# A change to a kernel

A Trainium2 kernel in raw Bass. Each change is traced through the code before it is run; then its result is given, and at the end why.

## The inputs

From the reference program:

~~~python
D_MODEL = 1024
BATCH = 1
SEQ = 256
DEPTH = 2
D_MLSTM = D_MODEL
N_MLSTM_HEADS = 4
MLSTM_HEAD_DIM = D_MLSTM // N_MLSTM_HEADS
D_CONV = D_MODEL
N_CONV_GROUPS = 8
D_MIX = D_MLSTM + D_CONV
D_IN_PROJ = 2 * D_MLSTM + 2 * D_CONV
MLSTM_CONV_K = 4
CONFORMER_CONV_K = 31
CHUNK = 128
D_FF = 4 * D_MODEL
N_ADA = 6
EPS = 1e-6
DEPTH_2 = 1
MEM_LEN = 256
RMS_EPS = 1e-6
NEG_INF = -1e30
FORCE = 1e6
POOL_WINDOWS = (2, 4, 8, 16)
POOL_GROUPS = len(POOL_WINDOWS)
POOL_GROUP_DIM = D_MODEL // 8
POOL_WIDTH = POOL_GROUPS * POOL_GROUP_DIM
NSA_HEADS = 16
NSA_KV_HEADS = 4
NSA_GROUP = NSA_HEADS // NSA_KV_HEADS
HEAD_DIM = 64
NSA_WIDTH = NSA_HEADS * HEAD_DIM
KV_WIDTH = NSA_KV_HEADS * HEAD_DIM
CMP_LEN = 32
CMP_STRIDE = 16
SEL_BLOCK = 64
N_SELECT = 16
WINDOW = 512
NSA_Q_BLOCK = 64
X_HEADS = 4
X_HEAD_DIM = 128
X_WIDTH = X_HEADS * X_HEAD_DIM
N_BUCKETS = 32
MAX_DISTANCE = 128
PEER_HEADS = 8
N_KEYS = 128
N_EXPERTS = N_KEYS * N_KEYS
PEER_QDIM = 256
PEER_HALF = PEER_QDIM // 2
def setup_inputs(seed=0):
    out = dict(first_inputs(seed))
    for name, value in second_inputs(seed + 1).items():
        if name != "x":
            out[name + "_2"] = value
    return out
def setup_inputs(seed=0):
    import zlib
    import numpy as np
    out = dict(_drawn_inputs(seed))
    spreads = {}
    factors = {'b_conv_m': 5.224,
     'g_mh': 3.716,
     'b_dw': 3.966,
     'g_cn': 2.967,
     'b_cn': 8.0,
     'pe_k_2': 64.0,
     'g_mem_2': 8.0,
     'g_ffn_2': 5.874,
     'rel_bias_2': 3.061,
     'pool_scale_2': 3.895}
    for name, (base, spread) in spreads.items():
        noise = np.random.default_rng([zlib.crc32(name.encode()), seed]).standard_normal(out[name].shape)
        drawn = base * np.exp(spread * noise) if base else spread * noise
        out[name] = __import__('jax').numpy.asarray(drawn.astype(out[name].dtype))
    for name, factor in factors.items():
        out[name] = (out[name] * factor).astype(out[name].dtype)
    return out
~~~

## The kernel

This version passes the check below. Parts that the changes do not touch are left out, as marked.

~~~python
from contextlib import ExitStack
import concourse.bass as bass
import numpy as np
from concourse import mybir
ALU = mybir.AluOpType
ACT = mybir.ActivationFunctionType
AX = mybir.AxisListType
F32 = mybir.dt.float32
U32 = mybir.dt.uint32
P = 128
T = 256
D = 1024
CT = D // P
DEPTH = 2
H = 4
DH = 256
# ... lines 17 to 29 left out
B_ADA, G_PRE_MIX, G_PRE_MLP, G_POST_MIX, G_POST_MLP = 0, 48, 56, 64, 72
B_CONV_M, G_MH, B_DW, G_CN, B_CN = 80, 88, 96, 104, 112
W_DW, W_CONV = 120, 368
NPC = 400
NH, G, R, HD = 16, 4, 4, 64
N_BUCKETS = 32
CMP_LEN, CMP_STRIDE = 32, 16
NCMP = (T - CMP_LEN) // CMP_STRIDE + 1
# ... lines 38 to 84 left out
def job_columns(a, name, l, j):
# ... lines 86 to 99 left out
    base = name.rstrip("0123456789")
    j = int(name[len(base):])
    if base in ("pool", "qx", "gm"):
        c = {"pool": 0, "qx": QX0, "gm": GM0}[base] + 256 * j
        return a["w_in_2"][0][:, c:c + 256]
    if base in ("memk", "memv"):
        c = 512 * (base == "memv") + 256 * j
        return a["w_mem_kv_2"][0][:, c:c + 256]
    if base in ("pool_out", "x_out"):
# ... lines 109 to 161 left out
def build_program(nc, a, out):
    ctx = ExitStack()
    with ctx:
        def sb(name, shape, dt=F32):
            return ctx.enter_context(nc.sbuf_tensor(name, shape, dt))
        ring = sb("ring", [P, RING, SLOT])
        xT = sb("xT", [P, CT, T])
        hT = sb("hT", [P, CT, T])
        tmp = sb("tmp", [P, CT, T])
        region = sb("region", [P, 32768])
        at = 0
        def cut(n):
            nonlocal at
            at += n
            return region[:, at - n:at]
# ... lines 177 to 208 left out
        bias = [piece(26624, 2048).rearrange("p (h t) -> p h t", h=NH), piece(28672, 4096).rearrange("p (h t) -> p h t", h=NH)]
        blk = tmp[:, :, :].rearrange("p c t -> p (c t)")[:, 0:1920].rearrange("p (m g c i) -> p m g c i", m=2, g=2, i=CMP_LEN)
        win = [tmp[:, 0:4, :], tmp[:, 4:8, :]]
# ... lines 212 to 217 left out
        g_ffn = tmp[:, 4:8, :].rearrange("p c t -> p (c t)")
# ... lines 219 to 224 left out
        cand = tmp[:, 0:2, :]
        g_fin = ring[:, 0, 0:D]
        y_acc, xy_acc, yg_acc, y_sq, yg_sq, xy = (tmp[:, k, :] for k in range(6))
        y_diag, x_diag = tmp[:, 6, :], tmp[:, 7, :]
        wvT = tmp[:, :, :]
        y = hT
        small = sb("small", [P, 3584])
        def small_piece(lo, n, rows=P):
            return small[0:rows, lo:lo + n]
        pc = sb("pc", [P, DEPTH, NPC])
        modc = sb("modc", [P, DEPTH, 48])
        mod_scale = sb("mod_scale", [P, DEPTH, 4, CT])
        mod_sum = sb("mod_sum", [P, DEPTH * ADA_TILES])
# ... lines 238 to 244 stand in the diff
        causal = sb("causal", [P, 2, T])
        wpg = small_piece(1504, 512).rearrange("p (g d) -> p g d", g=4)
        pick = small_piece(2048, 1024).rearrange("p (h q) -> p h q", h=CT)
# ... lines 248 to 257 stand in the diff
        ada_first = region[:, 0:16384].rearrange("p (j m d) -> p j m d", j=PAIRS, d=D)
        zrow = small_piece(3072, 256, H)
        rows = small_piece(1536, 512, H).rearrange("p (s t) -> p s t", s=2)
        rcol = sb("rcol", [P, 2, H])
        wlog = small_piece(0, 512).rearrange("p (s t) -> p s t", s=2)
        sT = small_piece(512, 512).rearrange("p (s t) -> p s t", s=2)
        en_b = small_piece(1024, 256)
        den = small_piece(1280, 256)
        pc2 = sb("pc2", [P, 20])
        pe_T = sb("pe_T", [P, 2, CMP_LEN])
        wgn = small_piece(0, 384).rearrange("p (k n) -> p k n", k=CT)
        bgate = small_piece(448, 96).rearrange("p (s n) -> p s n", s=2)
        has = sb("has", [P, 1])
        cmpc = small_piece(384, 60).rearrange("p (m g c) -> p m g c", m=2, g=2)
        cmp_rows = small_piece(3072, 256, 2 * NCMP)
        vc = small_piece(544, 256, NCMP).rearrange("p (g e) -> p g e", g=2)
        pcmp = small_piece(800, 120).rearrange("p (b r c) -> p b r c", b=2, r=R)
        pcmpT = small_piece(920, 512, NCMP).rearrange("p (r t) -> p r t", r=R)
        stat = small_piece(1432, 72).rearrange("p (b n m r) -> p b n m r", b=2, n=3, m=3)
        rc = piece(21504, 1024).rearrange("p (g t) -> p g t", g=4)
        mstat = sb("mstat", [P, 2, 2])
        warm = sb("warm", [P, 1])
        top_v = small_piece(0, 64).rearrange("p (c k) -> p c k", k=TOPK)
        top_i = small_piece(256, 64).bitcast(U32).rearrange("p (c k) -> p c k", k=TOPK)
        top_f = small_piece(512, 64).rearrange("p (c k) -> p c k", k=TOPK)
        best = small_piece(768, 32).rearrange("p (c k) -> p c k", k=TOPK)
        pos = small_piece(896, 32).bitcast(U32).rearrange("p (c k) -> p c k", k=TOPK)
        half = small_piece(1024, 64).bitcast(U32).rearrange("p (c k) -> p c k", c=2)
        half_f = small_piece(1280, 64).rearrange("p (c k) -> p c k", c=2)
        part = small_piece(1536, 64).rearrange("p (c k) -> p c k", c=2)
        ids = small_piece(1792, 256).bitcast(U32)
        gate = small_piece(2048, 256).rearrange("p (u k) -> p u k", k=TOPK)
        gsum = sb("gsum", [P, 2 * PH])
        dots = small_piece(2304, 256).rearrange("p (u k) -> p u k", k=TOPK)
        wgt = small_piece(2560, 256).rearrange("p (u k) -> p u k", k=TOPK)
        iota16 = sb("iota16", [P, TOPK])
        bias_dram = nc.dram_tensor("bias_dram", (P, NH, 512), F32, kind="Internal").ap()
        pj = [ctx.enter_context(nc.psum_tensor(f"pj{i}", [P, 2, T], F32)) for i in range(2)]
        st = ctx.enter_context(nc.psum_tensor("st", [P, CT, T], F32))
        ms = [ctx.enter_context(nc.psum_tensor(f"ms{i}", [P, 2, T], F32)) for i in range(2)]
        sems = {}
        def sem(name):
            if name not in sems:
                sems[name] = ctx.enter_context(nc.semaphore(name))
            return sems[name]
        ring_full = [sem(f"ring_full{i}") for i in range(RING)]
        jobs = weight_jobs()
        job_at = {j: n for n, j in enumerate(jobs)}
        full_at = []
        for n, j in enumerate(jobs):
# ... lines 308 to 315 left out
        for (g, s), names in zip(UNITS, FILL):
            for k, name in enumerate(names):
# ... lines 318 to 331 left out
        def _(sp):
            sp.dma_start(c_act, a["c"].partition_broadcast(P)).then_inc(sem("c_in"), 16)
            n = 0
            for what in EARLY:
                if what == "x":
                    sp.dma_start(xT[:, :, :], a["x_cols"]).then_inc(sem("x_in"), 16)
                elif what == "cols":
                    sp.dma_start(pc[:, :, :], a["cols"]).then_inc(sem("params_in"), 16)
                elif what == "ring":
                    sp.dma_start(ring[:, n, :], a["ring_w"][n]).then_inc(ring_full[n], 16)
                    n += 1
                else:
                    j = int(what[3:])
                    sp.dma_start(ada_first[:, j], a["ada_first"][j]).then_inc(sem(f"ada_first{j}"), 16)
            sp.dma_start(pc2[:, :], a["cols2"]).then_inc(sem("params2_in"), 16)
            sp.dma_start(pe_T[:, :, :], a["pe_cols"]).then_inc(sem("params2_in"), 16)
            def load_layer(l):
                if l:
                    sp.wait_ge(sem("head_done"), H * l)
                sp.dma_start(wqkv[:, :, :, :], a["wqkv"][l]).then_inc(sem("wqkv_in"), 16)
                sp.dma_start(wg[:, :, :], a["wg"][l]).then_inc(sem("wg_in"), 16)
                if l:
                    sp.wait_ge(sem("x_spread"), 2 * l)
# ... lines 355 to 361 stand in the diff
                    sp.dma_start(ring[:, n % RING, :], a["ring_w"][n]).then_inc(ring_full[n % RING], 16)
                if name == "w_in" and j == 3:
                    load_layer(l)
            sp.wait_ge(sem("slot_used"), len(jobs))
            sp.dma_start(g_fin, a["g_final_2"].partition_broadcast(P)).then_inc(sem("g_fin_in"), 16)
            sp.wait_ge(sem("u_used"), SLOTS)
            for n, (s, lo, hi) in enumerate(((0, 0, D), (1, 0, 512), (1, 512, D))):
                sp.wait_ge(sem("out_ready"), n + 1)
                sp.dma_start(out[0, P * s:P * s + P, lo:hi], h_tok[:, s, lo:hi]).then_inc(sem("out_done"), 16)
            sp.wait_ge(sem("out_done"), 48)
        @block.gpsimd
        def _(pool):
            nc.gpsimd.memset(ident[:, :], 0.0).then_inc(sem("pool_c"), 1)
# ... lines 375 to 380 stand in the diff
            nc.gpsimd.memset(zrow[:, :], 0.0).then_inc(sem("pool_c"), 1)
            pool.wait_ge(sem("pool_c"), 4)
            nc.gpsimd.affine_select(out=ident[:, :], in_=ident[:, :], compare_op=ALU.not_equal, fill=1.0, base=0,
# ... lines 384 to 393 stand in the diff
                                    pattern=[[0, 1]], channel_multiplier=1)
            nc.gpsimd.iota(iota16[:, :], pattern=[[1, TOPK]], base=0, channel_multiplier=0,
                           allow_small_or_imprecise_dtypes=True).then_inc(sem("pool_c"), 1)
            pool.wait_ge(sem(f"ada_first{PAIRS - 1}"), 16)
            for n in range((DEPTH * ADA_TILES - ADA_FIRST) // 2):
# ... lines 399 to 412 left out
            for s in range(2):
                n = P * (s + 1)
                src = bass.AP(tensor=bias_dram.tensor, offset=255 - P * s, ap=[[NH * 512 - 1, P], [512, NH], [1, n]])
                pool.dma_start(bias[s], src).then_inc(sem("toeplitz_in"), 16)
# ... lines 417 to 447 left out
        def _(pe):
# ... lines 449 to 464 left out
            def column_sums(tiles, at):
                for k, src in enumerate(tiles):
                    for s in range(2):
                        i = nc.tensor.matmul(ms[0][:, 0, at + 2 * k + s:at + 2 * k + s + WIDE], src[:, P * s:P * s + P], ones[:, 0:WIDE], start=True, stop=True)
# ... lines 469 to 505 left out
            pe.wait_ge(sem("consts"), 1)
            for c in range(CT):
                pe.wait_ge(sem("x_squared"), c + 1)
                i = nc.tensor.matmul(ms[1][:, 0, :], ones[:, :], tmp[:, c, :], start=(c == 0), stop=(c == CT - 1))
            i.then_inc(sem("x_summed"), 1)
            for s in range(2):
                for c in range(CT):
                    i = nc.tensor.matmul(ms[0][:, 0, CT * s + c:CT * s + c + WIDE], tmp[:, c, P * s:P * s + P], ones[:, 0:WIDE], start=True, stop=True)
            i.then_inc(sem("x_summed"), 1)
            def wide_tile(job, m, b):
                w = ring_slot(job).rearrange("p (k n) -> p k n", n=256)
                for k in range(CT):
                    i = nc.tensor.matmul(b[:, m, :], w[:, k, P * m:P * m + P], hT[:, k, :], start=(k == 0), stop=(k == CT - 1))
                if m == 1:
                    i.then_inc(sem("slot_used"), 1)
            def wide(name, l, js, first_wait=None):
                if first_wait is not None:
                    banks = [take_bank(), take_bank()]
                    ws = [ring_slot((name, l, j)).rearrange("p (k n) -> p k n", n=256) for j in js[:2]]
                    for k in range(CT):
                        pe.wait_ge(sem("h_ready"), first_wait + k + 1)
                        for w, b in zip(ws, banks):
                            for m in range(2):
                                i = nc.tensor.matmul(b[:, m, :], w[:, k, P * m:P * m + P], hT[:, k, :], start=(k == 0 and m == 0), stop=(k == CT - 1 and m == 1))
# ... lines 530 to 536 left out
            def wide_first(js):
                banks = [take_bank(), take_bank()]
                def step(n, k):
                    w = ring_slot(("w_in", 0, js[n])).rearrange("p (k n) -> p k n", n=256)
                    for m in range(2):
                        i = nc.tensor.matmul(banks[n][:, m, :], w[:, k, P * m:P * m + P], hT[:, k, :], start=(k == 0 and m == 0), stop=(k == CT - 1 and m == 1))
# ... lines 543 to 551 left out
            for l in range(DEPTH):
# ... lines 553 to 556 left out
                    wide("w_in", l, W_IN_ORDER[:10], 16 * l)
                def fold_gates(c):
                    if c == 0:
                        pe.wait_ge(sem("wg_in"), 48 * (l + 1))
# ... lines 561 to 567 stand in the diff
                drained = bank
                pe.wait_ge(sem("wqkv_in"), 16 * (l + 1))
                def heads_of(m, src, ready=None):
                    for h in range(H):
# ... lines 572 to 574 left out
                        for e in range(2):
                            for d in range(2):
                                i = nc.tensor.matmul(b[:, e, :], wqkv[:, m, 2 * h + d, P * e:P * e + P], src[:, 2 * h + d, :],
# ... lines 578 to 590 left out
                for n, j in enumerate(W_IN_ORDER[10:12]):
# ... lines 592 to 595 left out
                        fold_gates(4 * n + 2 * m + 1)
                if l:
                    wide_tile(("w_in", l, 4), 0, st[:, 0:2, :])
                heads_of(0, xc, "xc_ready")
# ... lines 600 to 616 stand in the diff
                    b = take_bank()
                    for n in range(2):
                        mem_half("memk1", n, b)
                else:
# ... lines 621 to 623 left out
                for s in range(2):
                    i = nc.tensor.transpose(ms[0][:, 0, H * s:H * s + H], lrow[:, 2, P * s:P * s + P], ident[0:H, 0:H])
                i.then_inc(sem("r_turned"), 1)
                for h in range(H):
                    hn = l * H + h
                    if h == 0:
# ... lines 630 to 636 stand in the diff
                        for d in range(2):
                            i = nc.tensor.matmul(ms[1][:, s, t0:T], kT[:, 2 * h + d, P * s:P * s + P], qT[:, 2 * h + d, t0:T],
                                                 start=(d == 0), stop=(d == 1))
                    i.then_inc(sem("scores_made"), 1)
# ... lines 641 to 649 left out
                    for e in range(2):
                        for s in range(2):
                            i = nc.tensor.matmul(st[:, 6 + e, P * s:T], vtok[:, s, DH * h + P * e:DH * h + P * e + P], sT[:, s, P * s:T],
# ... lines 653 to 656 left out
                for h in range(H):
                    if h == 3:
                        keep_awake(ms[1][:, 0, :], 2)
                    pe.wait_ge(sem("head_done"), l * H + h + 1)
# ... lines 661 to 670 stand in the diff
                    i = nc.tensor.matmul(st[:, 4 + c, :], ones[:, :], U[:, 16 + c, :], start=True, stop=True)
                    if c % 2:
                        i.then_inc(sem("gn_summed"), 1)
# ... lines 674 to 677 left out
                for h in range(H):
                    i = nc.tensor.matmul(st[:, h, :], pick[:, h, :], vwide[:, :], start=True, stop=True)
# ... lines 680 to 698 left out
                    i = nc.tensor.matmul(st[:, c - 4, :], ones[:, :], U[:, 16 + c, :], start=True, stop=True)
                    if c % 2:
                        i.then_inc(sem("gn_summed"), 1)
# ... lines 702 to 708 stand in the diff
                out_half(2, begun[2], 0)
                pe.wait_ge(sem("var_inverse"), 2 * l + 2)
                for c in range(CT):
                    i = nc.tensor.matmul(st[:, c, :], pick[:, c, :], vwide[:, :], start=True, stop=True)
# ... lines 713 to 724 left out
                for j in range(16):
                    w = ring_slot(("w_ff2", l, j)).rearrange("p (k n) -> p k n", n=P)
                    if l == 0 and j == 12:
                        pe.wait_ge(sem("mem_scaled"), 1)
                        for c in range(CT):
                            for s in range(2):
                                i = nc.tensor.transpose(st[:, c, P * s:P * s + P], memtok[:, s, P * c:P * c + P], ident[:, :])
# ... lines 732 to 747 left out
            def columns(name, src, by="proj_drained", k_tiles=CT, tiles=(0, 1), last=True):
                w = second_slot(name).rearrange("p (k n) -> p k n", k=k_tiles)
                b = take_bank(by)
                for n, m in enumerate(tiles):
                    for k in range(k_tiles):
                        i = nc.tensor.matmul(b[:, n, :], w[:, k, P * m:P * m + P], src[:, k, :], start=(k == 0), stop=(k == k_tiles - 1))
# ... lines 754 to 757 left out
            def tokens(name, src):
                w = second_slot(name).rearrange("p (k n) -> p k n", k=CT)
                b = take_bank()
                for n in range(2):
                    for k in range(CT):
                        i = nc.tensor.matmul(b[:, n, :], src[:, k, P * n:P * n + P], w[:, k, :], start=(k == 0), stop=(k == CT - 1))
                i.then_inc(sem("slot_used"), 1)
            firsts = [(second_slot(name).rearrange("p (k n) -> p k n", k=CT), take_bank()) for name in ("kcmp", "vcmp")]
            for k in range(CT):
                pe.wait_ge(sem("h_ready"), 4 * CT + k + 1)
                for w, b in firsts:
                    for m in range(2):
                        i = nc.tensor.matmul(b[:, m, :], w[:, k, P * m:P * m + P], hT[:, k, :], start=(k == 0 and m == 0), stop=(k == CT - 1 and m == 1))
                    if k == CT - 1:
                        i.then_inc(sem("slot_used"), 1)
            for j in range(4):
                w = second_slot(f"q{j}").rearrange("p (k r n) -> p k r n", k=CT, r=2)
                b = take_bank()
                for r in range(2):
                    for k in range(CT):
                        i = nc.tensor.matmul(b[:, r, :], w[:, k, r, :], hT[:, k, :], start=(k == 0), stop=(k == CT - 1))
                i.then_inc(sem("slot_used"), 1)
            columns("ksel", hT)
            tokens("vsel", hT)
            columns("kwin", hT)
            tokens("vwin", hT)
# ... lines 784 to 792 left out
            for m in range(2):
                for k in range(CT):
                    i = nc.tensor.matmul(pair[0][:, m, :], w[:, k, P * m:P * m + P], hT[:, k, :], start=(k == 0), stop=(k == CT - 1))
                    if m and k == CT - 1:
                        i.then_inc(sem("slot_used"), 1)
                    i = nc.tensor.matmul(pair[1][:, 0, 48 * m:48 * m + 48], hT[:, k, P * m:P * m + P], wgn[:, k, :], start=(k == 0), stop=(k == CT - 1))
                if m == 0:
                    pe.wait_ge(sem("cmp_kept"), 1)
                    for n in range(2):
                        t = nc.tensor.transpose(ms[1][:, 0, 32 * n:32 * n + 2 * NCMP], cmp_rows[:, P * n:P * n + P], ident[0:2 * NCMP, 0:2 * NCMP])
# ... lines 803 to 873 left out
            def fill(name):
# ... lines 875 to 986 left out
        def _(act):
            steps = 0
            def link(i):
                nonlocal steps
                steps += 1
                i.then_inc(sem("act_step"), 1)
                act.wait_ge(sem("act_step"), steps)
# ... lines 994 to 997 left out
            def std_x():
# ... lines 999 to 1001 left out
                nc.scalar.activation(x_inv, x_pos, ACT.Sqrt, bias=eps_col[:, 0:1], scale=1.0 / D).then_inc(sem("x_std"), 1)
            def norm_pair(n):
                act.wait_ge(sem("sums_kept"), n + 1)
                nc.scalar.activation(y_inv, y_sum, ACT.Sqrt, bias=eps_col[:, 0:1], scale=1.0 / D).then_inc(sem("y_std"), 1)
                act.wait_ge(sem("y_inv_ready"), n + 1)
                for s in range(2):
                    i = nc.scalar.activation(y_diag[:, P * s:P * s + P], ident[:, :], ACT.Copy, scale=y_inv[:, s:s + 1])
# ... lines 1009 to 1013 left out
            for c in range(CT):
                nc.scalar.activation(tmp[:, c, :], xT[:, c, :], ACT.Square).then_inc(sem("x_squared"), 1)
            act.wait_ge(sem("consts"), 1)
            nc.scalar.activation(gsum[:, 0:1], eps_col[:, :], ACT.Sqrt)
            act.wait_ge(sem("x_summed"), 1)
            nc.scalar.activation(x_rstd, ms[1][:, 0, :], ACT.Sqrt, bias=eps_col[:, 0:1], scale=1.0 / D).then_inc(sem("x_std"), 1)
# ... lines 1020 to 1032 left out
            def finish_h(l, shift):
                nonlocal h_tiles
                for c in range(CT):
                    h_tiles += 1
                    act.wait_ge(sem("h_scaled"), h_tiles)
                    nc.scalar.activation(hT[:, c, :], hT[:, c, :], ACT.Identity, bias=modc[:, l, shift + c:shift + c + 1]).then_inc(sem("h_ready"), 1)
            def drain_y(l, which, c, job, other=None):
# ... lines 1040 to 1042 left out
                src = (other or pj[bank % 2])[:, 0, :]
                nc.scalar.activation(y[:, c, :], src, ACT.Copy, scale=mod_scale[:, l, which, c:c + 1]).then_inc(sem("y_kept"), 1)
                if c > 1:
                    act.wait_ge(sem("y_summed"), CT * n + c)
                nc.scalar.activation(y_sq if c else y_acc, src, ACT.Square).then_inc(sem("proj_drained"), 1)
# ... lines 1048 to 1056 left out
            for l in range(DEPTH):
                finish_h(l, 0)
                if l == 0:
                    nc.scalar.activation(gsum[:, 0:1], eps_col[:, :], ACT.Sigmoid)
# ... lines 1061 to 1067 left out
                for h in range(H):
                    act.wait_ge(sem("conv_m_ready"), H * l + h + 1)
                    nc.scalar.activation(xc[:, 2 * h:2 * h + 2, :], xc[:, 2 * h:2 * h + 2, :], ACT.Silu).then_inc(sem("xc_ready"), 1)
                    if h == 1:
                        drain_u(l, W_IN_ORDER[11:12])
                        act.wait_ge(sem("wvg_made"), l + 1)
                        nc.scalar.copy(wvg, ms[0][:, 0, 0:64]).then_inc(sem("wvg_kept"), 1)
                    if h:
                        drain(qT[:, 2 * h - 2:2 * h, :], ACT.Copy)
                drain(qT[:, 6:8, :], ACT.Copy)
# ... lines 1078 to 1084 stand in the diff
                link(nc.scalar.activation(fgr[:, 1, :], fgr[:, 0, :], ACT.Abs))
                link(nc.scalar.activation(fgr[:, 1, :], fgr[:, 1, :], ACT.Exp, scale=-1.0))
                nc.scalar.activation(fgr[:, 2, :], fgr[:, 1, :], ACT.Ln, bias=ones[0:H, 0:1]).then_inc(sem("softplus"), 1)
                drain_u(l, [4], st[:, 0:2, :] if l else None)
                act.wait_ge(sem("m_ready"), l + 1)
                nc.scalar.activation(rows[:, 1, :], lrow[:, 1, :], ACT.Exp, scale=-1.0).then_inc(sem("rows_ready"), 1)
# ... lines 1091 to 1094 left out
                for h in range(H):
# ... lines 1096 to 1103 left out
                    if h < 3:
                        drain_u(l, [5 + h])
                        nc.scalar.activation(gsum[:, 0:1], eps_col[:, :], ACT.Exp)
                for h in range(H):
# ... lines 1108 to 1121 stand in the diff
                    nc.scalar.activation(U[:, 16 + c, :], U[:, 16 + c, :], ACT.Silu, bias=pc[:, l, B_CN + c:B_CN + c + 1],
                                         scale=pc[:, l, G_CN + c:G_CN + c + 1]).then_inc(sem("mix_ready"), 1)
                for c in range(CT):
                    if c == 0:
# ... lines 1126 to 1138 left out
                for c in range(CT):
                    drain_y(l, 3, c, ("w_ff2", l, 2 * c + 1))
                    if l == 0 and c == 3:
# ... lines 1142 to 1144 left out
                        nc.scalar.activation(mstat[:, 1, :], mstat[:, 0, :], ACT.Sqrt, bias=eps_col[:, 0:1], scale=1.0 / D).then_inc(sem("mem_std"), 1)
                    if l == 0 and c == 5:
                        act.wait_ge(sem("mem_turned"), 1)
                        act.wait_ge(sem("params2_in"), 32)
                        for m in range(CT):
                            i = nc.scalar.activation(memT[:, m, :], st[:, m, :], ACT.Copy, scale=pc2[:, G_MEM2 + m:G_MEM2 + m + 1])
# ... lines 1151 to 1155 left out
            def drain2(dst, name, func=ACT.Copy, shape=None):
                nonlocal bank
                act.wait_ge(sem("slot_used"), job_at[(name, 2, 0)] + 1)
                src = pj[bank_of()][:, :, :]
                if shape:
                    src = src.rearrange("p a t -> p (a t)")
                bank += 1
                return nc.scalar.activation(dst, src, func).then_inc(sem("proj_drained"), 1)
# ... lines 1164 to 1191 left out
            def keep_fill(name):
# ... lines 1193 to 1196 left out
                elif name == "mix":
                    for m in range(2):
                        act.wait_ge(sem("mixed"), m + 1)
                        for k in range(2):
                            c = 2 * m + k
                            i = nc.scalar.activation(poolT[:, c, :], pj[bank_of()][:, k, :], ACT.Copy, scale=pc2[:, POOL_SC2 + c:POOL_SC2 + c + 1])
# ... lines 1203 to 1288 left out
            def diagonals(g):
                first, size = GROUPS[g]
                act.wait_ge(sem("wgt_ready"), g + 1)
                for m in range(first, first + size):
# ... lines 1293 to 1295 left out
                    nc.scalar.activation(diag[:, m % NDIAG, :], ident[:, :], ACT.Copy, scale=wgt[:, u, k:k + 1]).then_inc(sem("diag_ready"), 1)
            for s in range(2):
                act.wait_ge(sem("acc_made"), s + 1)
                link(nc.scalar.activation(h_tok[:, s, :], acc[:, s, :], ACT.Square, accum_out=mstat[:, 0, s:s + 1]))
                nc.scalar.activation(mstat[:, 1, s:s + 1], mstat[:, 0, s:s + 1], ACT.Sqrt, bias=eps_col[:, 0:1], scale=1.0 / D).then_inc(sem("row_std"), 1)
                if s:
                    gate_exp(0)
                for hf in range(2):
                    act.wait_ge(sem("tok_turned"), 2 * s + hf + 1)
                    nc.scalar.copy(hT[:, 4 * hf:4 * hf + 4, P * s:P * s + P], pj[bank_of()][:, :, :].rearrange("p a t -> p (a t)").rearrange("p (c t) -> p c t", t=P)).then_inc(sem("hp_ready"), 1)
# ... lines 1306 to 1319 left out
            def final_std(s):
                act.wait_ge(sem("v_used"), (2 * PH - 1 + s) * TOPK)
                link(nc.scalar.activation(h_tok[:, s, :], acc[:, s, :], ACT.Square, accum_out=mstat[:, 0, s:s + 1]))
                nc.scalar.activation(mstat[:, 1, s:s + 1], mstat[:, 0, s:s + 1], ACT.Sqrt, bias=eps_col[:, 0:1], scale=1.0 / D).then_inc(sem("row_std"), 1)
# ... lines 1324 to 1346 left out
            nc.scalar.activation(mstat[:, 1, 1:2], mstat[:, 0, 1:2], ACT.Sqrt, bias=mstat[:, 1, 0:1], scale=1.0 / D).then_inc(sem("row_std"), 1)
        @block.vector
        def _(dve):
# ... lines 1350 to 1356 left out
            def link(i):
                dve.wait_ge(sem("dve_step"), count(i))
# ... lines 1359 to 1425 left out
            def tap(l, dst, src, taps, w, bias, back, tiles, signal=None):
                for c in tiles:
                    wc = col(l, w, (taps - 1 - back) * CT + c)
                    if back == 0:
                        i = nc.vector.tensor_scalar(dst[:, c, :], src[:, c, :], wc, col(l, bias, c), ALU.mult, ALU.add)
                    else:
                        dve.wait_ge(sem("dve_step"), last[c])
                        i = nc.vector.scalar_tensor_tensor(dst[:, c, back:T], src[:, c, 0:T - back], wc, dst[:, c, back:T], ALU.mult, ALU.add)
# ... lines 1434 to 1449 left out
            def ada_tile(w, at=None):
                nonlocal ada_at
                at = ada_at if at is None else at
                nc.vector.tensor_tensor_reduce(w, w, c_act, 1.0, 0.0, ALU.mult, ALU.add, mod_sum[:, at:at + 1]).then_inc(sem("ada_used"), 1)
# ... lines 1454 to 1458 left out
            def first_h(c):
# ... lines 1460 to 1462 left out
                nc.vector.scalar_tensor_tensor(hT[:, c, :], xT[:, c, :], mod_scale[:, 0, 0, c:c + 1], x_rstd, ALU.mult, ALU.mult).then_inc(sem("h_scaled"), 1)
# ... lines 1464 to 1475 left out
            def modulation(l, first, last_col, kinds):
                dve.wait_ge(sem("ada_used"), ADA_TILES * l + last_col)
                link(nc.vector.tensor_tensor(modc[:, l, first:last_col], mod_sum[:, ADA_TILES * l + first:ADA_TILES * l + last_col], pc[:, l, B_ADA + first:B_ADA + last_col], ALU.add))
                for n in kinds:
                    src, g, one = ((8, G_PRE_MIX, 1.0), (32, G_PRE_MLP, 1.0), (16, G_POST_MIX, 0.0), (40, G_POST_MLP, 0.0))[n]
                    i = nc.vector.scalar_tensor_tensor(mod_scale[:, l, n, :], modc[:, l, src:src + 8], one, pc[:, l, g:g + 8], ALU.add, ALU.mult)
# ... lines 1482 to 1494 left out
                first_h(c)
            dve.wait_ge(sem("x_summed"), 2)
            invs += 1
            link_to(nc.vector.tensor_reduce(x_sum, ms[0][:, 0, 0:2 * CT].rearrange("p (s c) -> p s c", c=CT), AX.X, ALU.add), "x_sum_kept", invs)
            dve.wait_ge(sem("consts"), 1)
            dve.sem_inc(sem("mod_kept"), 1)
            dve.wait_ge(sem("pool_c"), 6)
            for l in range(DEPTH):
                long_conv(l, 0)
                long_conv(l, 1)
                long_conv(l, 2)
                short_conv(l)
                long_conv(l, 3)
                if l == 0:
                    ada_chunks(2)
# ... lines 1510 to 1516 stand in the diff
                dve.wait_ge(sem("rcol_kept"), l + 1)
                for h in range(H):
                    hn = l * H + h
# ... lines 1520 to 1525 left out
                    for s in range(2):
                        i = nc.vector.scalar_tensor_tensor(sT[:, s, P * s:T], ms[1][:, s, P * s:T], DH ** -0.5, wlog[:, s, P * s:T], ALU.mult, ALU.mult)
# ... lines 1528 to 1535 left out
                    nc.vector.tensor_tensor(tmp[:, 2 * h:2 * h + 2, :], st[:, 6:8, :], den[:, :].unsqueeze(1).broadcast_to([P, 2, T]), ALU.mult).then_inc(sem("head_done"), 1)
                if l == 0:
                    modulation(0, 16, 24, (2,))
                for h in range(H):
                    dve.wait_ge(sem("hm_summed"), H * l + (2 if h < 2 else 4))
                    for e in range(2):
                        i = nc.vector.scalar_tensor_tensor(tmp[:, 2 * h + e, :], st[:, h, :], -1.0 / DH, tmp[:, 2 * h + e, :], ALU.mult, ALU.add)
                    i.then_inc(sem("hm_centred"), 1)
                dve.wait_ge(sem("var_std"), 2 * l + 1)
                nc.vector.reciprocal(vrow, vrow).then_inc(sem("var_inverse"), 1)
                dve.wait_ge(sem("hm_spread"), l + 1)
                def times_z(b):
                    dve.wait_ge(sem("dve_step"), scaled[b])
                    nc.vector.tensor_tensor(U[:, 8 + 2 * b:10 + 2 * b, :], tmp[:, 2 * b:2 * b + 2, :], U[:, 8 + 2 * b:10 + 2 * b, :],
                                            ALU.mult).then_inc(sem("mlstm_ready"), 1)
                scaled = []
                for b in range(4):
                    for c in (2 * b, 2 * b + 1):
                        i = nc.vector.scalar_tensor_tensor(tmp[:, c, :], tmp[:, c, :], col(l, G_MH, c), st[:, c // 2, :], ALU.mult, ALU.mult)
# ... lines 1555 to 1563 left out
                dve.wait_ge(sem("var_std"), 2 * l + 2)
                nc.vector.reciprocal(vrow, vrow).then_inc(sem("var_inverse"), 1)
# ... lines 1566 to 1586 left out
            for m in range(2):
                for g in range(2):
                    for hf in range(2):
                        src = cmpT[:, m, g, 16 * hf:16 * hf + 16 * NCMP].rearrange("p (c i) -> p c i", i=16)
                        i = nc.vector.tensor_tensor(blk[:, m, g, :, 16 * hf:16 * hf + 16], src,
# ... lines 1592 to 1597 left out
            def merge(job, tiles, branch, how):
# ... lines 1599 to 1601 left out
                src = pj[b][:, :, :]
                g = gm[:, CT * branch + tiles:CT * branch + tiles + 2, :]
                dst = merged[:, tiles:tiles + 2, :]
                if how == "first":
                    i = nc.vector.tensor_tensor(dst, src, g, ALU.mult)
                    return i.then_inc(sem("merge_drained"), 1)
                link(nc.vector.tensor_tensor(g, src, g, ALU.mult))
# ... lines 1609 to 1652 left out
            def pool_windows():
# ... lines 1654 to 1656 left out
                src = poolT
                for k in range(4):
# ... lines 1659 to 1661 left out
                    src = dst
# ... lines 1663 to 1803 left out
~~~

## The check

Each version is built for the chip and then run in the instruction-level simulator with its race detector on. The run must end, and the outputs must be finite and agree with the reference within bounds. A version can fail by a data race, a semaphore race, a deadlock, NaN or inf, wrong values, a read of memory that it has not written, or a refusal by the build. The simulator fills memory that was never written with NaN and refuses most reads of bytes that still belong to an earlier tile. The race detector takes semaphore waits and drains, with what follows from them, as order. Queue order serves between TensorE's matmuls and transposes, except in the row-tile case below; on another engine it does not order a compute instruction's write after an earlier compute instruction's read, whatever the distance. It also counts as data races, when nothing orders them, two engines on one PSUM bank and 32-partition quadrant, reads included; two matmuls from different row tiles of one tiling mode into one bank and quadrant; and two Pool instructions in which different Q7 cores both read or both write the same 16 partitions, the cores being counted from each operand's start partition. A wait on an engine's compute instruction covers its earlier compute instructions. Most reads of SBUF or PSUM bytes last written under another tensor's name are refused, padding included.

## Change 1, to the kernel above

~~~diff
--- before.py
+++ after.py
@@ -238,7 +238,7 @@
         wg = sb("wg", [P, 6, H * 2 * H])
         wvg = small_piece(1024, 2 * H * 2 * H)
         x_rstd = small_piece(512, T)
-        bg = sb("bg", [2 * H, 1])
+        bg = sb("bg", [64, 1])
         ident = sb("ident", [P, P])
         ones = sb("ones", [P, P])
         eps_col = sb("eps_col", [P, 1])
@@ -248,10 +248,11 @@
         sums = sb("sums", [P, 16])
         x_sum, y_sum, xy_sum, yg_sum = (sums[:, 2 * k:2 * k + 2] for k in range(4))
         y_inv, x_inv, t_sum, x_pos = (sums[:, 2 * k:2 * k + 2] for k in range(4, 8))
-        gates = small_piece(3328, 256, 2 * H)
+        gates = small_piece(3328, 256, 64)
         vwide = sb("vwide", [P, T])
-        vrow = vwide[0:CT, :]
+        vrow = vwide[0:64, :]
         to_row = sb("to_row", [P, CT, CT])
+        fold = to_row[0:64, CT - 1, :]
         grow = wqkv.rearrange("p m c e -> p (m c e)")[0:H, 0:7 * T].rearrange("p (n t) -> p n t", t=T)
         fgr = grow[:, 0:3, :]
         lrow = grow[:, 3:7, :]
@@ -355,7 +356,7 @@
                 else:
                     sp.wait_ge(sem("x_summed"), 2)
                 sp.dma_start(wvT, a["wvT"][l].rearrange("p (c d) -> p c d", d=DH)).then_inc(sem("wg_in"), 16)
-                sp.dma_start(bg[:, :], a["b_gates"][l].rearrange("(g o) -> g o", o=1)).then_inc(sem("wg_in"), 16)
+                sp.dma_start(bg[0:2 * H, :], a["b_gates"][l].rearrange("(g o) -> g o", o=1)).then_inc(sem("wg_in"), 16)
             for n, (name, l, j) in enumerate(jobs):
                 if n >= RING:
                     sp.wait_ge(sem("slot_used"), n - RING + 1)
@@ -375,6 +376,7 @@
             nc.gpsimd.memset(causal[:, :, :], 0.0).then_inc(sem("pool_c"), 1)
             nc.gpsimd.memset(pick[:, :, :], 0.0).then_inc(sem("pool_c"), 1)
             nc.gpsimd.memset(to_row[:, :, :], 0.0)
+            nc.gpsimd.memset(bg[:, :], 0.0)
             nc.gpsimd.memset(ones[:, :], 1.0)
             nc.gpsimd.memset(vwide[:, :], 0.0)
             nc.gpsimd.memset(eps_col[:, :], EPS)
@@ -384,10 +386,16 @@
                                     pattern=[[-1, P]], channel_multiplier=1)
             nc.gpsimd.affine_select(out=causal[:, :, :], in_=causal[:, :, :], compare_op=ALU.is_ge, fill=NEG, base=0,
                                     pattern=[[-P, 2], [1, T]], channel_multiplier=-1)
-            nc.gpsimd.affine_select(out=to_row[:, :, :], in_=to_row[:, :, :], compare_op=ALU.not_equal, fill=1.0, base=0,
-                                    pattern=[[1, CT], [-1, CT]], channel_multiplier=0)
-            nc.gpsimd.affine_select(out=pick[:, :, :], in_=pick[:, :, :], compare_op=ALU.not_equal, fill=1.0, base=0,
-                                    pattern=[[-1, CT], [0, P]], channel_multiplier=1).then_inc(sem("consts"), 1)
+            nc.gpsimd.affine_select(out=to_row[:, 0:CT - 1, :], in_=to_row[:, 0:CT - 1, :], compare_op=ALU.not_equal, fill=1.0, base=0,
+                                    pattern=[[1, CT - 1], [-1, CT]], channel_multiplier=0)
+            for at in (0, 16, 40, 56):
+                nc.gpsimd.affine_select(out=fold[:, :], in_=fold[:, :], compare_op=ALU.not_equal, fill=1.0, base=-at,
+                                        pattern=[[-1, 2 * H]], channel_multiplier=1)
+            for q in range(2):
+                own = pick[:, :, :].rearrange("p (r q) t -> p q r t", q=2)[:, q]
+                i = nc.gpsimd.affine_select(out=own, in_=own, compare_op=ALU.not_equal, fill=1.0, base=-32 * q,
+                                            pattern=[[-1, CT // 2], [0, P]], channel_multiplier=1)
+            i.then_inc(sem("consts"), 1)
             nc.gpsimd.memset(has[:, :], 1.0).then_inc(sem("pool_c"), 1)
             pool.wait_ge(sem("pool_c"), 5)
             nc.gpsimd.affine_select(out=has[:, :], in_=has[:, :], compare_op=ALU.is_ge, fill=0.0, base=-(CMP_LEN - 1),
@@ -561,7 +569,7 @@
                         pe.wait_ge(sem("x_sum_kept"), 1)
                     h, d = divmod(c, 2)
                     for e in range(2):
-                        i = nc.tensor.matmul(ms[0][:, 0, 8 * c:8 * c + 8], wvT[:, 2 * h + e, P * d:P * d + P], wg[:, 4 + e, 8 * h:8 * h + 8],
+                        i = nc.tensor.matmul(ms[0][:, 0, 32 * d + 8 * h:32 * d + 8 * h + 8], wvT[:, 2 * h + e, P * d:P * d + P], wg[:, 4 + e, 8 * h:8 * h + 8],
                                              start=(e == 0), stop=(e == 1))
                     if c == 2 * H - 1:
                         i.then_inc(sem("wvg_made"), 1)
@@ -600,17 +608,18 @@
                 heads_of(1, xc)
                 pe.wait_ge(sem("proj_drained"), bank)
                 pe.wait_ge(sem("wvg_kept"), l + 1)
-                n = 0
                 for m, src in enumerate((U, qT, kT)):
                     for e in range(2):
                         for h in range(H):
-                            c = 2 * h + e
-                            w = wg[:, 2 * (m - 1) + e, 8 * h:8 * h + 8] if m else wvg[:, 8 * c:8 * c + 8]
-                            i = nc.tensor.matmul(ms[0][0:2 * H, 0, :], w, src[:, c, :], start=(n == 0), stop=(n == 23))
-                            n += 1
+                            w = wg[:, 2 * (m - 1) + e, :] if m else wvg[:, 32 * e:32 * e + 32]
+                            q = h % 2
+                            i = nc.tensor.matmul(ms[0][32 * q:32 * q + 32, 0, :], w, src[:, 2 * h + e, :],
+                                                 start=(m == 0 and e == 0 and h < 2), stop=(m == 2 and e == 1 and h >= 2))
                 i.then_inc(sem("gates_made"), 1)
                 pe.wait_ge(sem("gates_kept"), l + 1)
-                nc.tensor.matmul(ms[0][0:H, 1, :], ident[0:2 * H, H:2 * H], gates[:, :], start=True, stop=True).then_inc(sem("fg_moved"), 1)
+                for n in (1, 0):
+                    i = nc.tensor.matmul(ms[0][0:H, n, :], fold[:, H * n:H * n + H], gates[:, :], start=True, stop=True)
+                i.then_inc(sem("fg_moved"), 1)
                 if l:
                     take_bank(other=True)
                     wide_tile(("w_in", l, 4), 1, st[:, 0:2, :])
@@ -630,7 +639,7 @@
                         pe.wait_ge(sem("rcol_kept"), l + 1)
                     else:
                         pe.wait_ge(sem("head_done"), hn)
-                    nc.tensor.matmul(ms[0][:, :, :].rearrange("p a t -> p (a t)"), pick[0:H, h, :],
+                    nc.tensor.matmul(ms[0][:, :, :].rearrange("p a t -> p (a t)"), pick[0:H, 2 * h, :],
                                      rows[:, :, :].rearrange("p a t -> p (a t)"), start=True, stop=True).then_inc(sem("rows_spread"), 1)
                     for s in range(2):
                         t0 = P * s
@@ -661,10 +670,16 @@
                     for e in range(2):
                         i = nc.tensor.matmul(st[:, h, :], ones[:, :], tmp[:, 2 * h + e, :], start=(e == 0), stop=(e == 1))
                     i.then_inc(sem("hm_summed"), 1)
-                for c in range(CT):
-                    if c % 2 == 0:
-                        pe.wait_ge(sem("hm_squared"), H * l + c // 2 + 1)
-                    i = nc.tensor.matmul(ms[0][0:CT, 0, :], to_row[:, c // 2, :], hT[:, c, :], start=(c == 0), stop=(c == CT - 1))
+                def to_rows(r):
+                    return to_row[:, :, :].rearrange("p r c -> p (r c)")[:, CT * r:CT * r + 32]
+                for r in range(H // 2):
+                    for e in range(2):
+                        for q in range(2):
+                            h = 2 * r + q
+                            if e == 0:
+                                pe.wait_ge(sem("hm_squared"), H * l + h + 1)
+                            i = nc.tensor.matmul(ms[0][32 * q:32 * q + 32, 0, :], to_rows(r), hT[:, 2 * h + e, :],
+                                                 start=(r == 0 and e == 0), stop=(r == H // 2 - 1 and e == 1))
                 i.then_inc(sem("var_made"), 1)
                 pe.wait_ge(sem("conv_ready"), 4 * (l + 1))
                 for c in range(4):
@@ -702,7 +717,8 @@
                 for c in range(CT):
                     if c % 2 == 0:
                         pe.wait_ge(sem("gn_squared"), 4 * l + c // 2 + 1)
-                    i = nc.tensor.matmul(ms[0][0:CT, 0, :], to_row[:, c, :], tmp[:, c, :], start=(c == 0), stop=(c == CT - 1))
+                    q = c % 2
+                    i = nc.tensor.matmul(ms[0][32 * q:32 * q + 32, 0, :], to_rows(c // 2), tmp[:, c, :], start=(c < 2), stop=(c >= CT - 2))
                 i.then_inc(sem("var_made"), 1)
                 take_bank(other=True)
                 begun.append(ms[1])
@@ -1078,7 +1094,7 @@
                 for h in range(H):
                     drain(kT[:, 2 * h:2 * h + 2, :], ACT.Copy)
                 act.wait_ge(sem("gates_made"), l + 1)
-                nc.scalar.activation(gates[:, :], ms[0][0:2 * H, 0, :], ACT.Identity, bias=bg[:, 0:1]).then_inc(sem("gates_kept"), 1)
+                nc.scalar.activation(gates[:, :], ms[0][0:64, 0, :], ACT.Identity, bias=bg[:, 0:1]).then_inc(sem("gates_kept"), 1)
                 act.wait_ge(sem("qkv_made"), 12 * (l + 1))
                 act.wait_ge(sem("fg_moved"), l + 1)
                 link(nc.scalar.activation(fgr[:, 0, :], ms[0][0:H, 1, :], ACT.Copy))
@@ -1108,14 +1124,14 @@
                     act.wait_ge(sem("hm_centred"), H * l + h + 1)
                     nc.scalar.activation(hT[:, 2 * h:2 * h + 2, :], tmp[:, 2 * h:2 * h + 2, :], ACT.Square).then_inc(sem("hm_squared"), 1)
                 act.wait_ge(sem("var_made"), 2 * l + 1)
-                nc.scalar.activation(vrow, ms[0][0:CT, 0, :], ACT.Sqrt, bias=eps_col[0:CT, 0:1], scale=1.0 / DH).then_inc(sem("var_std"), 1)
+                nc.scalar.activation(vrow, ms[0][0:64, 0, :], ACT.Sqrt, bias=eps_col[0:64, 0:1], scale=1.0 / DH).then_inc(sem("var_std"), 1)
                 if l:
                     drain(vx[:, :, 0:256], ACT.Copy, job=("memv0", 2, 0))
                 for b in range(4):
                     act.wait_ge(sem("gn_centred"), 4 * l + b + 1)
                     nc.scalar.activation(tmp[:, 2 * b:2 * b + 2, :], U[:, 16 + 2 * b:18 + 2 * b, :], ACT.Square).then_inc(sem("gn_squared"), 1)
                 act.wait_ge(sem("var_made"), 2 * l + 2)
-                nc.scalar.activation(vrow, ms[0][0:CT, 0, :], ACT.Sqrt, bias=eps_col[0:CT, 0:1], scale=1.0 / P).then_inc(sem("var_std"), 1)
+                nc.scalar.activation(vrow, ms[0][0:64, 0, :], ACT.Sqrt, bias=eps_col[0:64, 0:1], scale=1.0 / P).then_inc(sem("var_std"), 1)
                 for c in range(CT):
                     if c % 2 == 0:
                         act.wait_ge(sem("gn_scaled"), 4 * l + c // 2 + 1)
@@ -1510,7 +1526,7 @@
                 dve.wait_ge(sem("softplus"), l + 1)
                 link(nc.vector.scalar_tensor_tensor(lrow[:, 0, :], fgr[:, 0, :], 0.0, fgr[:, 2, :], ALU.min, ALU.subtract))
                 link(nc.vector.tensor_tensor_scan(lrow[:, 3, :], lrow[:, 0, :], zrow[:, :], 0.0, ALU.add, ALU.add))
-                link(nc.vector.tensor_tensor(lrow[:, 2, :], gates[0:H, :], lrow[:, 3, :], ALU.subtract))
+                link(nc.vector.tensor_tensor(lrow[:, 2, :], ms[0][0:H, 0, :], lrow[:, 3, :], ALU.subtract))
                 link(nc.vector.tensor_tensor_scan(lrow[:, 0, :], lrow[:, 2, :], zrow[:, :], 0.0, ALU.max, ALU.add))
                 nc.vector.tensor_scalar(rows[:, 0, :], lrow[:, 0, :], -1.0, None, ALU.mult)
                 nc.vector.tensor_tensor(lrow[:, 1, :], lrow[:, 3, :], lrow[:, 0, :], ALU.add).then_inc(sem("m_ready"), 1)
~~~

### Trace

**1. The hunks, in order.**
- `bg` grows from [8,1] to [64,1].
- `gates` gets 64 rows at `small` columns 3328 to 3584. `vrow` becomes `vwide[0:64]`. `fold` names `to_row[0:64, 7, :]`.
- The `bg` DMA now fills rows 0:8 only, and Pool gains a memset of `bg`.
- Pool's `to_row` select covers rows 0 to 6. Four selects build `fold`, two build `pick`, and the last increments `consts`.
- `fold_gates` writes columns 32d+8h of `ms[0]`.
- The gate matmuls write 32 rows at partition 0 or 32 of `ms[0]`, and two fold matmuls follow.
- The row spread uses `pick[0:H, 2*h, :]`.
- Both variance sums go to two column tiles through `to_rows`.
- ACT reads 64 partitions for `gates` and for both `vrow` writes.
- DVE reads `ms[0][0:H, 0, :]` in place of `gates[0:H]`.

**2. `bg`: is the memset ordered before the DMA?** For l=0 SP waits `x_summed` >= 2. PE increments that after `pe.wait_ge(sem("consts"), 1)`, and `consts` sits on a Pool instruction later than the memset. The chain orders the two writes. The 64-row read as ACT bias finds zeros in rows 8 to 63 and the DMA's data in rows 0 to 7, which PE waited for with `wg_in` >= 48 before the `gates_made` that ACT waits on.

**3. Pool: the selects after the memsets.** The printed `pool_c` increments before the wait are ident, causal, pick and zrow, which makes 4. The `to_row` and `bg` memsets precede zrow in the queue, so `pool.wait_ge(sem("pool_c"), 4)` covers them. The `to_row[:, 0:7]` select touches other bytes than `fold`. The two `pick` selects take alternate rows 2r and 2r+1, so they are disjoint from each other.

**4. Pool: the four `fold` selects.** The lines are `for at in (0, 16, 40, 56): nc.gpsimd.affine_select(out=fold[:, :], in_=fold[:, :], ...)`, with no increment and no wait inside the loop.
- Trip at=0 reads and writes partitions 0:64, columns 56:64 of `to_row`, placing ones at p = c.
- Trip at=16 reads the same bytes that the first trip writes, and writes the bytes that the first trip reads.
- Trips 40 and 56 do the same again.

Does anything order trip 2 after trip 1? The only candidate is Pool's queue. The check accepts queue order between TensorE's matmuls and transposes, except in the row-tile case, and states that on another engine it does not order a write after an earlier read. The Trainium skill, in its GPSIMD Engine Reference, says that completion gates whatever waits on the semaphore and does not hold back the next Pool instruction. All four operands start at partition 0, so each core meets only its own 16 partitions and the rule about different cores is not what is broken. The write-after-read between trips remains, and no wait or drain lies in the loop. The first `consts` wait comes after all four. The kernel puts a wait between the `has` memset and its in-place select: `pool.wait_ge(sem("pool_c"), 5)`. Here none exists. This is an unordered conflict on `fold`, on every schedule, and it arises during the constants' set-up.

**5. `pick` contents.** The expression is p - 32q - r, so `pick[32q+r, 2r+q, :]` is 1. For h=3 that is partition 33; for c=7, partition 35. In the row spread, `pick[0:H, 2*h]` has q=0 and r=h, so partition h is chosen; h=3 uses index 6, within 8. Correct.

**6. Variance sums.** `to_rows(r)` is flat columns 8r to 8r+31. Ones stand at columns r, r+9, r+18 and r+27. For r=3 the last flat column is 55, so `fold` (56 to 63) is not touched. Partition 32q+r receives the sum of head 2r+q, which is what `pick` selects. The extra partitions hold finite nonnegative sums, or zero, to which eps is added before Sqrt, so the reciprocal stays finite. Rows 64 to 127 of `vwide` stay zero from its memset. Starts are set once per quadrant (r=0, e=0, or c<2). The Trainium skill's PSUM page makes groups in different quadrants of one bank independent, so the second start does not clear the first group's bits. Sound.

**7. Gate matmuls.** New `w` is `wg[:, 2 * (m - 1) + e, :]`, all 32 columns, with no dependence on h. The output rows are 32q to 32q+31 with q = h % 2.
- First trip: m=0, e=0, h=0 starts quadrant 0, so row 8k+g holds W_k applied to src of head 0, for every k.
- h=1 starts quadrant 1.
- h=2 has start false and writes quadrant 0 again, so row 8k+g becomes W_k applied to (src0 + src2).
- Last trip: m=2, e=1, h=3 adds to quadrant 1.

Do separate heads land on separate rows? They do not, since the moving operands of heads 0 and 2 both add into all 32 rows.

**8. What `fold` then takes.** The offsets 0, 16, 40 and 56 choose blocks 0 and 2 of quadrant 0 and blocks 1 and 3 of quadrant 1. Row block 0 holds W_0·src0 + W_0·src2, and block 2 holds W_2·src0 + W_2·src2. The old code formed only W_h·src_h, by slicing `8 * h:8 * h + 8`. The cross terms W_0·src2, W_2·src0, W_1·src3 and W_3·src1 survive into the input and forget gates. For m=0 `wvg[:, 32*e:32*e+32]` has the same per-head columns and the same error. The bias in rows 0 to 7 is counted once, correctly. The values are finite and wrong in both layers.

**9. The moved DVE read.** `ms[0][0:H, 0, :]` is written by the n=0 fold matmul, which carries `fg_moved`. ACT waits for that, copies `ms[0][0:H, 1, :]` under `link`, then increments `softplus`, and DVE waits on `softplus`. The two readers of the bank are therefore ordered. The instruction has one PSUM input and one SBUF input, which is legal. PE's next printed write to that bank is the transpose of `lrow[:, 2]`, the result of this read; the wait in front of it is in left-out lines.

**10. `gates` rows and ACT reads.** ACT writes all 64 rows after `gates_made`, and PE waits `gates_kept` before the fold matmuls read them. Every one of the 64 PSUM partitions was written by 32-column outputs in both quadrants. K=64 from partition 0 matches for both operands.

**11. Weighing.** Two faults stand. The unordered in-place selects on `fold` occur at start-up, on every schedule, and fall directly under the check's rule for queues other than TensorE's. The gate cross terms come later and would give finite wrong outputs. The forecast is a data race on `fold` among the four Pool selects. Should the detector accept Pool's order there, wrong values from the gates are the expected failure instead.

Verdict before the run: it fails with a data race (chance of passing: 4 in 100).

### Result

The version failed with a data race.

~~~text
RaceCondition: Single-core race (core 0)
READ(to_row) without proper synchronization with prior op WRITE(to_row) which is Pool instruction #18, but this READ is only synchronized with Pool instructions through #13.
Prior Instruction I-417 :  PL TensorScalarAffineSelect out=[dt.float32@to_row_set+56:[[64, 64], [1, 8]]] in=[R[Pool_val_1065353216_418], dt.float32@to_row_set+56:[[64, 64], [1, 8]]] base=0 pattern=[[-1, 8]] channel_multiplier=1 compare_op=AluOpType.not_equal fill_value=nan 
Current Instruction I-420 :  PL TensorScalarAffineSelect out=[dt.float32@to_row_set+56:[[64, 64], [1, 8]]] in=[R[Pool_val_1065353216_421], dt.float32@to_row_set+56:[[64, 64], [1, 8]]] base=-16 pattern=[[-1, 8]] channel_multiplier=1 compare_op=AluOpType.not_equal fill_value=nan 
~~~

## Trying a fix

Step 4 found this race: I-417 is trip at=0 and I-420 trip at=16, both on `to_row` from column 56, with #18 unwaited. Step 7 found the hidden fault, heads sharing a quadrant. Selecting by slices of the ready `ident` needs no chain and no semaphore; each head needs its own quadrant.

~~~diff
--- before.py
+++ after.py
@@ -239,5 +239,5 @@
         wvg = small_piece(1024, 2 * H * 2 * H)
         x_rstd = small_piece(512, T)
-        bg = sb("bg", [64, 1])
+        bg = sb("bg", [P, 1])
         ident = sb("ident", [P, P])
         ones = sb("ones", [P, P])
@@ -249,9 +249,8 @@
         x_sum, y_sum, xy_sum, yg_sum = (sums[:, 2 * k:2 * k + 2] for k in range(4))
         y_inv, x_inv, t_sum, x_pos = (sums[:, 2 * k:2 * k + 2] for k in range(4, 8))
-        gates = small_piece(3328, 256, 64)
+        gates = small_piece(3328, 256)
         vwide = sb("vwide", [P, T])
         vrow = vwide[0:64, :]
         to_row = sb("to_row", [P, CT, CT])
-        fold = to_row[0:64, CT - 1, :]
         grow = wqkv.rearrange("p m c e -> p (m c e)")[0:H, 0:7 * T].rearrange("p (n t) -> p n t", t=T)
         fgr = grow[:, 0:3, :]
@@ -389,7 +388,4 @@
             nc.gpsimd.affine_select(out=to_row[:, 0:CT - 1, :], in_=to_row[:, 0:CT - 1, :], compare_op=ALU.not_equal, fill=1.0, base=0,
                                     pattern=[[1, CT - 1], [-1, CT]], channel_multiplier=0)
-            for at in (0, 16, 40, 56):
-                nc.gpsimd.affine_select(out=fold[:, :], in_=fold[:, :], compare_op=ALU.not_equal, fill=1.0, base=-at,
-                                        pattern=[[-1, 2 * H]], channel_multiplier=1)
             for q in range(2):
                 own = pick[:, :, :].rearrange("p (r q) t -> p q r t", q=2)[:, q]
@@ -613,11 +609,12 @@
                         for h in range(H):
                             w = wg[:, 2 * (m - 1) + e, :] if m else wvg[:, 32 * e:32 * e + 32]
-                            q = h % 2
-                            i = nc.tensor.matmul(ms[0][32 * q:32 * q + 32, 0, :], w, src[:, 2 * h + e, :],
-                                                 start=(m == 0 and e == 0 and h < 2), stop=(m == 2 and e == 1 and h >= 2))
+                            i = nc.tensor.matmul(ms[0][32 * h:32 * h + 32, 0, :], w, src[:, 2 * h + e, :],
+                                                 start=(m == 0 and e == 0), stop=(m == 2 and e == 1))
                 i.then_inc(sem("gates_made"), 1)
                 pe.wait_ge(sem("gates_kept"), l + 1)
                 for n in (1, 0):
-                    i = nc.tensor.matmul(ms[0][0:H, n, :], fold[:, H * n:H * n + H], gates[:, :], start=True, stop=True)
+                    for h in range(H):
+                        at = 40 * h + H * n
+                        i = nc.tensor.matmul(ms[0][0:H, n, :], ident[:, at:at + H], gates[:, :], start=(h == 0), stop=(h == H - 1))
                 i.then_inc(sem("fg_moved"), 1)
                 if l:
@@ -1095,5 +1092,5 @@
                     drain(kT[:, 2 * h:2 * h + 2, :], ACT.Copy)
                 act.wait_ge(sem("gates_made"), l + 1)
-                nc.scalar.activation(gates[:, :], ms[0][0:64, 0, :], ACT.Identity, bias=bg[:, 0:1]).then_inc(sem("gates_kept"), 1)
+                nc.scalar.activation(gates[:, :], ms[0][:, 0, :], ACT.Identity, bias=bg[:, 0:1]).then_inc(sem("gates_kept"), 1)
                 act.wait_ge(sem("qkv_made"), 12 * (l + 1))
                 act.wait_ge(sem("fg_moved"), l + 1)
~~~

The racing selects are gone. Columns 40h to 40h+7 of `ident` pick block h of quadrant h, the last ending at column 128, and four accumulating matmuls per half add them, so no cross term remains. The bias enters once, and the group for n=1 closes before n=0 starts. `gates` takes no more columns and no semaphore is added. The remaining risks are outputs at partition 96 and a race between the interleaved `pick` selects; both look modest. Chance of passing: 80 in 100.

The patched version passed the check.

The run confirms that the version with both cures passes; it was not run on a chip. With the `fold` loop gone, no select edits those bytes in place after another. This cures the race rather than quieting it, and adds no wait. It gives up the folded constant: eight matmuls on `ident` slices replace two. The four-quadrant gate sums keep the 32-row outputs. No run tested that hunk alone, so its need rests on the code.

## Why change 1 failed

The deciding rule comes from the check: waits and drains order Pool instructions, and queue position alone does not. The earlier kernel had a single in-place select on `to_row`, after `pool.wait_ge(sem("pool_c"), 4)`, so no select followed another on those bytes.

On a chip the harm is unclear. All four operands start at partition 0, so each core rereads its own partitions, while the Trainium skill's GPSIMD page warns of partitions that a different core wrote.

The trace in hindsight. Step 4 decided it, by finding the four in-place selects on `fold` with no wait in the loop. It closes on "The write-after-read between trips remains", which the check counts as well, but the reported pair is a read after a write, which its own bullets also set down.

The second fault, steps 7 and 8, was never shown by a message: the simulator stopped first, and the patched version mended both faults at once. The code supports it: with `q = h % 2` heads 0 and 2 share rows, as do 1 and 3. The patched version writes rows `32 * h:32 * h + 32` and takes block h of quadrant h at offsets 0, 40, 80 and 120, which is 32h + 8h.

Step 9 named PE's next printed write of that bank and left the wait in front of it to left-out lines.

To carry over. When one in-place instruction on an engine other than TensorE becomes several over the same bytes, check that each is ordered after the one before it, by a wait that covers that one or by a drain. Where this adds an increment to a semaphore already in use, recount the waits on it.
